# A change to a kernel

A Trainium2 kernel in Tile. Each change is traced through the code before it is run; then its result is given, and at the end why.

## The inputs

From the reference program:

~~~python
D_MODEL = 2048
BATCH = 1
SEQ = 256
DEPTH = 1
HEAD_DIM = 128
N_HEADS = D_MODEL // HEAD_DIM
N_KV_HEADS = 4
ROPE_DIM = HEAD_DIM // 4
ROPE_THETA = 500000.0
N_IDX_HEADS = 16
IDX_DIM = 64
IDX_ROPE_DIM = IDX_DIM // 4
TOPK_MAX = 256
Q_BLOCK = 128
D_RNN = (4 * D_MODEL // 3) // 256 * 256
LRU_BLOCKS = 16
LRU_BLOCK = D_RNN // LRU_BLOCKS
CONV_WIDTH = 4
LRU_C = 8.0
D_FF = (8 * D_MODEL // 3 + 255) // 256 * 256
LN_EPS = 1e-5
DN_ALPHA = (2.0 * DEPTH) ** 0.25
DN_BETA = (8.0 * DEPTH) ** -0.25
IN_WIDTHS = (N_HEADS * HEAD_DIM, N_KV_HEADS * HEAD_DIM, N_KV_HEADS * HEAD_DIM,
             N_IDX_HEADS * IDX_DIM, IDX_DIM, N_IDX_HEADS, D_RNN, D_RNN, 2 * D_MODEL)
IN_TOTAL = sum(IN_WIDTHS)
kernel_name = "hybrid_dsa_rglru_macaron_deepnorm"
_drawn_inputs = setup_inputs
def setup_inputs(seed: int = 0) -> dict:
    key = jax.random.key(seed)
    ks = jax.random.split(key, 24)
    f32 = jnp.float32
    L = DEPTH
    def nrm(k, shape, fan_in, mult=1.0):
        return jax.random.normal(k, shape, f32) * (fan_in ** -0.5) * mult
    def gain(k):
        return 1.0 + 0.02 * jax.random.normal(k, (L, D_MODEL), f32)
    def bias(k, n):
        return 0.02 * jax.random.normal(k, (L, n), f32)
    u = jax.random.uniform(ks[13], (L, D_RNN), f32, minval=0.9, maxval=0.999)
    s = u ** (1.0 / LRU_C)
    lru_lambda = jnp.log(s) - jnp.log1p(-s)
    return {
        "x": jax.random.normal(ks[0], (BATCH, SEQ, D_MODEL), f32),
        "positions": jnp.tile(jnp.arange(SEQ, dtype=jnp.int32)[None, :], (BATCH, 1)),
        "ffn1_w_in": nrm(ks[1], (L, D_MODEL, 2 * D_FF), D_MODEL),
        "ffn1_w_out": nrm(ks[2], (L, D_FF, D_MODEL), D_FF, DN_BETA),
        "ln1_g": gain(ks[3]),
        "ln1_b": bias(ks[4], D_MODEL),
        "w_in": nrm(ks[5], (L, D_MODEL, IN_TOTAL), D_MODEL),
        "conv_w": nrm(ks[6], (L, CONV_WIDTH, D_RNN), CONV_WIDTH),
        "conv_b": bias(ks[7], D_RNN),
        "lru_wa": nrm(ks[8], (L, LRU_BLOCKS, LRU_BLOCK, LRU_BLOCK), LRU_BLOCK),
        "lru_ba": bias(ks[9], D_RNN),
        "lru_wx": nrm(ks[10], (L, LRU_BLOCKS, LRU_BLOCK, LRU_BLOCK), LRU_BLOCK),
        "lru_bx": bias(ks[11], D_RNN),
        "lru_lambda": lru_lambda,
        "w_attn_branch": nrm(ks[12], (L, N_HEADS * HEAD_DIM, D_MODEL), N_HEADS * HEAD_DIM),
        "w_rnn_branch": nrm(ks[14], (L, D_RNN, D_MODEL), D_RNN),
        "w_out": nrm(ks[15], (L, D_MODEL, D_MODEL), D_MODEL, DN_BETA),
        "ln2_g": gain(ks[16]),
        "ln2_b": bias(ks[17], D_MODEL),
        "ffn2_w_in": nrm(ks[18], (L, D_MODEL, 2 * D_FF), D_MODEL),
        "ffn2_w_out": nrm(ks[19], (L, D_FF, D_MODEL), D_FF, DN_BETA),
        "ln3_g": gain(ks[20]),
        "ln3_b": bias(ks[21], D_MODEL),
    }
def setup_inputs(seed=0):
    import zlib
    import numpy as np
    out = dict(_drawn_inputs(seed))
    spreads = {}
    factors = {'ln1_g': 2.724,
     'conv_b': 4.052,
     'lru_ba': 45.345,
     'lru_bx': 34.224,
     'ln2_g': 2.877,
     'ln2_b': 2.797,
     'ln3_g': 8.268,
     'ln3_b': 7.957}
    for name, (base, spread) in spreads.items():
        noise = np.random.default_rng([zlib.crc32(name.encode()), seed]).standard_normal(out[name].shape)
        drawn = base * np.exp(spread * noise) if base else spread * noise
        out[name] = __import__('jax').numpy.asarray(drawn.astype(out[name].dtype))
    for name, factor in factors.items():
        out[name] = (out[name] * factor).astype(out[name].dtype)
    return out
~~~

## The kernel

This version passes the check below. Parts that the changes do not touch are left out, as marked.

~~~python
from collections import deque
from contextlib import ExitStack
import concourse.bass as bass
import concourse.tile as tile
from concourse import mybir
from concourse._compat import with_exitstack
F32 = mybir.dt.float32
F32R = mybir.dt.float32r
I32 = mybir.dt.int32
AF = mybir.ActivationFunctionType
OP = mybir.AluOpType
AX = mybir.AxisListType.X
P = 128
S = 256
D = 2048
FF = 5632
NK = D // P
NKF = FF // P
NBK = NKF // 2
SEGS = ((0, 2), (2, 6), (6, 10), (10, 14), (14, 18), (18, 22))
NH = 16
NKV = 4
NIH = 16
RNN = 2560
NR = RNN // P
EPS = 1e-5
ALPHA = 2.0 ** 0.25
THETA = 500000.0
TOPK = 64
NEG = -1e30
TAKEN = -3e38
ATT_SCALE = 128.0 ** -0.5
WI_SCALE = 16.0 ** -0.5 * 64.0 ** -0.5
LRU_C = 8.0
GRP = 4
TPG = NR // GRP
TAIL, HEAD = 32, 128
LRU_COLS = (0, 512, 256, 256, 256 + 10 * 128)
COLS = {}
_n = 0
for _k, _w in (("ln1_g", NK), ("ln1_b", NK), ("ln2_g", NK), ("ln2_b", NK), ("conv_w", 4 * NR),
               ("conv_b", NR), ("ba", NR), ("bx", NR), ("lam", NR)):
    COLS[_k] = (_n, _w)
    _n += _w
NCOLS = _n
LAG = 2
U_BUFS = 53
Z_BUFS = 1
T_BUFS = 8
RAW_BUFS = 4
RAWF_BUFS = 2
WS_BUFS = 1
HL_BUFS = 5
AHEAD = 4
LOADS = 4
FORMS = ("p1q3", "p2", "q5p7", "q4p6")
PIECE = 1024
FAST = (0, 1, 2, 3)
BANKS = {"c": (0, 1), "p1q3": (2, 0), "p2": (0,), "q5p7": (3,), "q4p6": (1, 2)}
FAST_A = (2, 3)
def block_plan(chunks, fills, lead=2, n=4, late=True):
    plain = [("c", k) for q in range(n) if q not in chunks for k in (4 * q, 4 * q + 2)]
    forms = [(f, q) for q in chunks for f in FORMS]
    rest = ["o"] * fills
    plan = [(rest.pop(), 0) for _ in range(min(lead, fills))] + plain[:1]
    plain = plain[1:]
    slow = []
    while plain or rest:
        for which in (plain, rest) if late else (rest, plain):
            if which:
                p = which.pop(0)
                slow.append((p, 0) if p == "o" else p)
    if not forms:
        return plan + slow
    step = len(forms) / (len(slow) + 1)
    n = 0
    for i, f in enumerate(forms):
        plan.append(f)
        while len(slow) > n and i + 1 >= (n + 1) * step:
            plan.append(slow[n])
            n += 1
    return plan
FOUR = (9, 12, 15, 18, 21)
def layer_plans():
    three = (1, 2, 3)
    plans = [block_plan((), 0)] * 2
    plans += [block_plan((1, 3), 2, 0)] + [block_plan(three, 2, 2, late=False)] * 3
    for n in range(6, NBK):
        plans.append(block_plan(FAST if n in FOUR else three, 4, 3))
    return plans
FILLS = [(g, nb, 2 * p) for g, (b0, b1) in enumerate(SEGS[:-1]) for nb in range(4) for p in range(b1 - b0)]
PLANS = layer_plans()
PLAN_A = block_plan(FAST_A, 0, 0)
GATE_FAST = ((3,), (3,), (3,), FAST_A, FAST_A, FAST_A, (), ())
YA_FAST = ((), (0, 1), (0, 1), (0, 1))
YR_FAST = ((0, 1), (0, 1), (0,), (0,))
MG_FAST = ((), (0, 1), (0, 1))
YA_FORMS = (0, 1)
YR_FORMS = (0, 1)
MG_FORMS = (0, 1)
LAG_MG = (7, 4)
A_ORDER = (6, 7, None, 4, 5, 0, 1, 2, 3)
assert sum(f == "o" for p in PLANS for f, _ in p) == len(FILLS)
OUT_LAST = ([(nb, k) for nb in (0, 1) for k in (0, 2, 4)] + [(nb, 6) for nb in (0, 1)]
            + [(nb, k) for nb in (2, 3) for k in (0, 2, 4, 6)])
LAG_T = (7, 6)
LAG_LN = 3
WIDE = 2
LAG_ROPE = 6
class Weights:
    def __init__(self, nc, pool, pieces, on_piece):
        self.nc, self.pool, self.on_piece = nc, pool, on_piece
        self.fast_pool = None
        self.wide = None
        self.pieces = pieces
        self.raw = {}
        self.sums = {}
        self.hl = {}
        self.loaded = 0
        self.split = 0
        self.cur = -1
        self.limit = None
        self.off = 0
    def key(self, i):
        ap, form = self.pieces[i]
        return id(ap) if form else i
    def size(self, i):
        ap, form = self.pieces[i]
        return ap.shape[1] if not form else 512 if form == "p2" else PIECE
    def load_to(self, i, between=None):
        nc = self.nc
        while self.loaded <= min(i, len(self.pieces) - 1):
            ap, form = self.pieces[self.loaded]
            k = self.key(self.loaded)
            if k not in self.raw:
                n = ap.shape[1]
                if form:
                    t = self.fast_pool.tile([P, 2 * PIECE], F32, name=f"rf{self.loaded}", tag="rf", bufs=RAWF_BUFS)
                else:
                    t = self.pool.tile([P, PIECE], F32, name=f"raw{self.loaded}", tag="raw", bufs=RAW_BUFS)
                self.raw[k] = t
                if between:
                    between(self.loaded)
                if self.loaded:
                    nc.sync.dma_start(t[:, :n], ap)
                else:
                    nc.sync.dma_start(t[:, :n // 2], ap[:, :n // 2])
                    nc.sync.dma_start(t[:, n // 2:n], ap[:, n // 2:])
            self.loaded += 1
    def operand(self, k, form):
        v = self.nc.vector
        b = self.raw[k].rearrange("p (r j c) -> p j r c", r=2, j=4)
        if form == "p1q3":
            t = self.fast_pool.tile([P, PIECE], F32, name=f"ws{self.split}", tag="ws", bufs=WS_BUFS)
            t = self.sums[k] = t.rearrange("p (f r c) -> p f r c", f=2, r=2)
            v.tensor_tensor(t, b[:, 0:4:3], b[:, 1:2].to_broadcast([P, 2, 2, 256]), op=OP.add)
            return b[:, 0:4:3]
        t = self.sums[k]
        if form == "p2":
            v.tensor_tensor(b[:, 1], t[:, 1], b[:, 0], op=OP.add)
            return b[:, 2:3]
        if form == "q5p7":
            v.tensor_tensor(b[:, 0], b[:, 1], b[:, 2], op=OP.add)
            return t
        del self.sums[k]
        return b[:, 0:2]
    def split_to(self, i, step=PIECE):
        nc = self.nc
        while self.split <= min(i, len(self.pieces) - 1):
            form = self.pieces[self.split][1]
            self.load_to(self.split)
            k = self.key(self.split)
            if self.split >= len(self.pieces) - WIDE:
                h, l = ([self.wide() for _ in range(2)] for _ in range(2))
                for c in range(2):
                    src = self.raw[k][:, c * 512:(c + 1) * 512]
                    nc.scalar.activation(h[c], src, AF.Copy)
                    nc.vector.tensor_tensor(l[c], src, h[c], op=OP.subtract)
                self.hl[self.split] = (h, l)
                del self.raw[k]
                self.split += 1
                continue
            h = self.pool.tile([P, PIECE], F32R, name=f"wh{self.split}", tag="wh", bufs=HL_BUFS)
            l = self.pool.tile([P, PIECE], F32R, name=f"wl{self.split}", tag="wl", bufs=HL_BUFS)
            n = self.size(self.split)
            if form:
                parts = [(self.operand(k, form), *(x[:, :n].rearrange("p (f r c) -> p f r c", r=2, c=256)
                                                   for x in (h, l)))]
            else:
                parts = [tuple(x[:, q:min(n, q + step)] for x in (self.raw[k], h, l)) for q in range(0, n, step)]
            for src, hp, lp in parts:
                nc.scalar.activation(hp, src, AF.Copy)
                self.last = nc.vector.tensor_tensor(lp, src, hp, op=OP.subtract)
            self.hl[self.split] = (h, l)
            if form in (None, FORMS[-1]):
                del self.raw[k]
            self.split += 1
    def unit(self, n):
        if self.cur < 0 or self.off == self.size(self.cur):
            self.hl.pop(self.cur, None)
            self.cur += 1
            self.off = 0
            self.load_to(self.cur + AHEAD + LOADS)
            self.split_to(self.limit or self.cur + AHEAD)
            self.on_piece(self.size(self.cur) * (1 if self.pieces[self.cur][1] else 2))
        h, l = self.hl[self.cur]
        o = self.off
        self.off += n
        assert self.off <= self.size(self.cur)
        if self.cur >= len(self.pieces) - WIDE:
            return h[o // 512], l[o // 512]
        return h[:, o:o + n], l[:, o:o + n]
class Background:
    def __init__(self):
        self.lanes = {}
    def add(self, lane, gen, width=1, pace=0):
        self.lanes.setdefault(lane, [deque(), [], width, pace, 0])[0].append(gen)
    def step(self, work=2 * PIECE):
        for lane in list(self.lanes):
            queue, active, width, pace, saved = self.lanes[lane]
            self.lanes[lane][4] = saved + work
            if saved + work < pace:
                continue
            self.lanes[lane][4] = max(0, saved + work - pace) if pace else 0
            for g in list(active):
                if next(g, StopIteration) is StopIteration:
                    active.remove(g)
            if len(active) < width and queue:
                g = queue.popleft()
                if next(g, StopIteration) is not StopIteration:
                    active.append(g)
    def busy(self, lane):
        return lane in self.lanes and bool(self.lanes[lane][0] or self.lanes[lane][1])
    def drain(self, *lanes):
        while any(self.busy(l) for l in lanes):
            self.step()
class Lazy:
    def __init__(self, n, per, make, ahead=1):
        self.n, self.per, self.make, self.ahead = n, per, make, ahead
        self.tiles = []
        self.made = 0
        self.halves = None
    def __len__(self):
        return self.n
    def __getitem__(self, k):
        while self.made < min(self.n // self.per, k // self.per + 1 + self.ahead):
            self.tiles += self.make(self.made)
            self.made += 1
        return self.tiles[k]
@with_exitstack
def tile_layer(ctx, tc, x_fm, x_tm, pos, f1a, f1o, wA, wki, wB, wG, lru, wab, wrb, wo, f2a, f2o,
               cols_d, ln1_g, ln1_b, ln2_g, ln2_b, ln3_g, ln3_b, out):
    nc = tc.nc
    pool = ctx.enter_context(tc.tile_pool(name="sb", bufs=1))
    spill = ctx.enter_context(tc.tile_pool(name="dr", bufs=1, space=bass.MemoryType.DRAM))
    psum = ctx.enter_context(tc.tile_pool(name="ps", bufs=1, space=bass.MemoryType.PSUM))
    ctx.enter_context(tc.manual_schedule(engines={mybir.EngineType.PE, mybir.EngineType.SP, mybir.EngineType.Pool}))
    V, A, T, G = nc.vector, nc.scalar, nc.tensor, nc.gpsimd
    count = [0]
    def name(s):
        count[0] += 1
        return f"{s}{count[0]}"
    def U(s="u", dt=F32):
        return pool.tile([P, 512], dt, name=name(s), tag="u", bufs=U_BUFS)
    def UHL(s):
        return U(s, F32R).rearrange("p (a t) -> p a t", a=2)
    def T1(s="t"):
        return lane[0].tile([P, S], F32, name=name(s), tag="t", bufs=T_BUFS)
    def SM(n, s="s", dt=F32):
        return pool.tile([P, 32], dt, name=name(s), tag="sm", bufs=21)[:, :n]
    def C(shape, s, dt=F32):
        return pool.tile(shape, dt, name=s)
    def MM():
        return psum.tile([P, 512], F32, name=name("mm"), tag="mm", bufs=4)
    def BP():
        return psum.tile([P, 512], F32, name=name("bp"), tag="bp", bufs=4)
    bg = Background()
    pieces = []
    def plain(aps):
        for ap in aps:
            for o in range(0, ap.shape[1], PIECE):
                pieces.append((ap[:, o:min(ap.shape[1], o + PIECE)], None))
    def block_pieces(ap, plan, fills=None, fo=None):
        chunk = {}
        for f, k in plan:
            if f == "c":
                pieces.append((ap[:, k * 512:k * 512 + PIECE], None))
            elif f == "o":
                g, nb, k = next(fills)
                k += 2 * SEGS[g][0]
                pieces.append((fo[nb][:, k * 512:k * 512 + PIECE], None))
            else:
                if k not in chunk:
                    chunk[k] = ap[:, k * 2048:(k + 1) * 2048]
                pieces.append((chunk[k], f))
    def ffn_pieces(fa, fo):
        fills = iter(FILLS)
        for n, plan in enumerate(PLANS):
            block_pieces(fa[n], plan, fills, fo)
        for nb, k in OUT_LAST:
            k += 2 * SEGS[-1][0]
            plain([fo[nb][:, k * 512:k * 512 + PIECE]])
    ffn_pieces(f1a, f1o)
    for i, b in enumerate(A_ORDER):
        if b is None:
            plain([wki])
        elif i == 0:
            plain([wA[b]])
        else:
            block_pieces(wA[b], PLAN_A)
    RX, RG = 0, NR
    for b in range(6):
        block_pieces(wG[b], block_plan(GATE_FAST[b], 0, 0))
    for b in range(4):
        block_pieces(wab[b], block_plan(YA_FAST[b], 0, 0))
    for i in range(NR + LAG):
        if i < NR:
            plain([wB[RX + i], wB[RG + i]])
        if i >= LAG:
            g, c = divmod(i - LAG, TPG)
            o = sum(LRU_COLS[:c])
            if LRU_COLS[c]:
                plain([lru[g][:, o:o + LRU_COLS[c]]])
    for b in range(6, 8):
        block_pieces(wG[b], block_plan(GATE_FAST[b], 0, 0))
    for b in range(4):
        block_pieces(wrb[b], block_plan(YR_FAST[b], 0, 0, NR // 4))
    for nb in range(3):
        block_pieces(wo[nb], block_plan(MG_FAST[nb], 0, 0))
    plain([wo[3]])
    ffn_pieces(f2a, f2o)
    W = Weights(nc, pool, pieces, bg.step)
    W.wide = lambda: U("wd", F32R)
    W.fast_pool = ctx.enter_context(tc.tile_pool(name="f1", bufs=1))
    lane, first_home, shared = [None], {}, ExitStack()
    def share(which):
        shared.close()
        p = shared.enter_context(tc.tile_pool(name=name(which), bufs=1))
        lane[0] = p if which == "t" else None
        first_home.clear()
        if which == "s":
            first_home.update({0: p, 1: p})
    ctx.enter_context(shared)
    share("s")
    xraw = [U("x") for _ in range(NK // 2)]
    def load_x_fm(k2):
        nc.sync.dma_start(xraw[k2], x_fm[:, k2 * 512:(k2 + 1) * 512])
    def split_x(k2):
        r = []
        for c in range(2):
            src = xraw[k2][:, c * S:(c + 1) * S]
            hl = UHL("xs")
            A.activation(hl[:, 0], src, AF.Copy)
            V.tensor_tensor(hl[:, 1], src, hl[:, 0], op=OP.subtract)
            r.append(hl)
        return r
    xs = []
    W.load_to(3, load_x_fm)
    for k2 in range(4, NK // 2):
        load_x_fm(k2)
    cols = C([P, NCOLS], "cols")
    G.dma_start(cols, cols_d)
    posi = C([P, 2], "posi", I32)
    G.dma_start(posi, pos)
    jp = C([P, P], "jp", I32)
    G.iota(jp, pattern=[[1, P]], base=0, channel_multiplier=-1)
    invf = C([P, 16], "invf")
    for i in range(16):
        G.memset(invf[:, i:i + 1], float(THETA ** (-(2.0 * i) / 32)))
    mhalf = C([P, 1], "mhalf")
    G.memset(mhalf, -0.5)
    def col(k, i):
        o, w = COLS[k]
        return cols[:, o + i:o + i + 1]
    ident = C([P, P], "ident")
    tri = C([P, P], "tri")
    cs = C([P, 2, 16], "cs")
    sn = C([P, 2, 16], "sn")
    hba = C([P, NR], "hba")
    hbx = C([P, NR], "hbx")
    sp2 = C([P, NR], "sp2")
    def first_consts():
        V.tensor_scalar(ident, jp, 0.0, None, op0=OP.is_equal)
        yield
    def consts():
        V.tensor_scalar(tri, jp, 0.0, NEG, op0=OP.is_gt, op1=OP.mult)
        posf = SM(2)
        V.tensor_copy(posf, posi)
        yield
        ang = SM(32)
        for t in range(2):
            V.tensor_scalar(ang[:, t * 16:t * 16 + 16], invf, posf[:, t:t + 1], None, op0=OP.mult)
        yield
        for dst, turn, shift in ((sn, 0.0, 0.0), (cs, 0.25, 1.5707963267948966)):
            k = SM(32)
            r = SM(32)
            V.tensor_scalar(k, ang, 0.15915494309189535, turn, op0=OP.mult, op1=OP.add)
            V.tensor_scalar(k, k, 12582912.0, None, op0=OP.add)
            V.tensor_scalar(k, k, 12582912.0, None, op0=OP.subtract)
            V.scalar_tensor_tensor(r, k, -6.28125, ang, op0=OP.mult, op1=OP.add)
            V.scalar_tensor_tensor(r, k, -0.0019350051879882812, r, op0=OP.mult, op1=OP.add)
            yield
            V.scalar_tensor_tensor(r, k, -3.019916050195849e-07, r, op0=OP.mult, op1=OP.add)
            V.tensor_scalar(r, r, shift, None, op0=OP.add)
            V.tensor_scalar(r, r, 3.1415925, -3.1415925, op0=OP.min, op1=OP.max)
            A.activation(dst.rearrange("p a b -> p (a b)"), r, AF.Sin)
            yield
        o, w = COLS["ba"]
        V.tensor_scalar(hba, cols[:, o:o + w], 0.5, None, op0=OP.mult)
        o, w = COLS["bx"]
        V.tensor_scalar(hbx, cols[:, o:o + w], 0.5, None, op0=OP.mult)
        o, w = COLS["lam"]
        lam = cols[:, o:o + w]
        y = SM(NR)
        ya = SM(NR)
        n = SM(NR)
        yield
        V.tensor_scalar(y, lam, -1.0, 0.0, op0=OP.mult, op1=OP.max)
        V.tensor_scalar(n, lam, -1.0, None, op0=OP.mult)
        V.tensor_tensor(ya, lam, n, op=OP.max)
        V.tensor_scalar(ya, ya, 86.0, None, op0=OP.min)
        V.tensor_scalar(n, ya, 1.4426950408889634, 12582912.0, op0=OP.mult, op1=OP.add)
        V.tensor_scalar(n, n, 12582912.0, None, op0=OP.subtract)
        yield
        r = SM(NR)
# ... lines 426 to 459 left out
    def later(gen, ins):
        while True:
            with tc.issue_after(ins):
                if next(gen, StopIteration) is StopIteration:
                    return
            yield
    def left(src, forms, k):
# ... lines 467 to 473 left out
        if k in first_home:
            h, l = (first_home[0].tile([P, 512], F32R, name=name("s0"), tag="s0", bufs=4) for _ in range(2))
# ... lines 476 to 478 left out
        V.tensor_tensor(l, s, h, op=OP.subtract)
        forms[k] = h, l
    def left_x(forms):
        for q in FAST:
            for k in (2 * q, 2 * q + 1):
                left((xraw[k][:, :S], xraw[k][:, S:]), forms, k)
                yield
    def left_later(src, forms, k):
        yield
        left(src, forms, k)
    def left_again(x, forms, chunks):
        for k in (2 * q + r for q in chunks for r in range(2)):
            f = [T1(), T1()]
            for c in range(2):
                V.tensor_tensor(f[c], x[2 * k + c][:, 0], x[2 * k + c][:, 1], op=OP.add)
            yield
            left(f, forms, k)
            yield
    xf = {}
    bg.add("main", later(first_consts(), W.last.ins))
    bg.add("main", later(left_x(xf), W.last.ins))
    Y = [[None] * 4 for _ in range(2)]
    def load_x():
        for _ in range(4):
            yield
        for nb in range(4):
            for t in range(2):
                Y[t][nb] = U("y")
                nc.sync.dma_start(Y[t][nb], x_tm[t * P:(t + 1) * P, nb * 512:(nb + 1) * 512])
            yield
        for nb in range(4):
            for t in range(2):
                A.activation(Y[t][nb], Y[t][nb], AF.Copy, scale=ALPHA)
                yield
    bg.add("y", load_x())
    def row(v, nb, s):
        t = U(s)
        G.dma_start(t, bass.AP(tensor=v.tensor, offset=v.offset + nb * 512, ap=[[0, P], [1, 512]]))
        return t
# ... lines 518 to 531 left out
    def mmB(ps, x, w, first, last):
        T.matmul(ps, w[0], x.rearrange("p a t -> p (a t)"), start=first, stop=False)
        T.matmul(ps[:, :S], w[1], x[:, 0], start=False, stop=last)
    def blockB(x):
        ps = MM()
        for k in range(len(x)):
            mmB(ps, x[k], W.unit(P), k == 0, k == len(x) - 1)
        return ps
    def three(ps, xh, xl, w, start, stop):
        T.matmul(ps, xh, w[0], start=start, stop=False)
        T.matmul(ps, xh, w[1], start=False, stop=False)
        T.matmul(ps, xl, w[0], start=False, stop=stop)
    def tokens(ps, x, t, w, start, stop):
        three(ps, x[:, 0, t * P:(t + 1) * P], x[:, 1, t * P:(t + 1) * P], w, start, stop)
    def eager(x, ps):
        ln, x.halves = x.halves, None
        base = W.cur + 1
        W.limit = base + AHEAD
        ws = []
        for k in range(8):
            if k == 6:
                ln.half(1)
            ws.append(W.unit(512))
            tokens(ps[0], ln.first[k], 0, ws[k], k == 0, False)
        for k in range(8):
            tokens(ps[1], x[k], 1, ws[k], k == 0, False)
            if k % 2:
                W.split_to(base + AHEAD + 1 + k // 2)
        W.limit = None
    def blockF(x, forms, plan, fill):
        c = e = None
        first, last = {}, {}
        for i, (f, k) in enumerate(plan):
            for b in BANKS.get(f, ()):
                first.setdefault(b, i)
                last[b] = i
        skip = 0
        if getattr(x, "halves", None):
            c = [MM(), MM()]
            eager(x, c)
            skip = 4
        for i, (form, k) in enumerate(plan):
            if i < skip:
                continue
            if form == "o":
                fill()
                continue
            if not c:
                c = [MM(), MM()]
            start, stop = ([f.get(b) == i for b in range(4)] for f in (first, last))
            if form == "c":
                for j in (k, k + 1):
                    w = W.unit(512)
                    for t in range(2):
                        tokens(c[t], x[j], t, w, start[t] and j == k, stop[t] and j > k)
                continue
            if not e:
                e = [BP(), BP()]
            c11, c12, c21 = c[0][:, :S], c[0][:, S:], c[1][:, :S]
            p1, p6, p7, q5 = e[0][:, :S], e[0][:, S:], e[1][:, :S], e[1][:, S:]
            fs = [forms[2 * k + r] for r in range(2)]
            def xop(i, t):
                return [tuple(x[4 * k + 2 * r + i][:, a, t * P:(t + 1) * P] for a in range(2)) for r in range(2)]
            def sop(i):
                return [tuple(v[:, i * P:(i + 1) * P] for v in fs[r]) for r in range(2)]
            def run(ps, ops, start, stop):
                for r in range(2):
                    three(ps, *ops[r], W.unit(S), start and r == 0, stop and r == 1)
            if form == "p1q3":
                run(p1, xop(0, 0), start[2], stop[2])
                run(c12, sop(3), start[0], stop[0])
            elif form == "p2":
                run(c11, xop(1, 0), start[0], stop[0])
            elif form == "q5p7":
                run(q5, sop(0), start[3], False)
                run(p7, sop(2), False, stop[3])
            else:
                run(c21, xop(1, 1), start[1], stop[1])
                run(p6, sop(1), start[2], stop[2])
        return c, e
    def blockA(x, finish=None, lag=0, ln=None):
        ps = [MM(), MM()]
        n = len(x)
        def half(t, k, w):
            tokens(ps[t], x[k], t, w, k == 0, k == n - 1)
        k = 0
        if getattr(x, "halves", None):
            eager(x, ps)
            k = 8
        lead = 2 * lag
        ranges = [(k, k + 2) for k in range(k, n, 2)]
        if finish:
            ranges = ranges[:-lag] + [(n - lead, n)]
        for k0, k1 in ranges:
            ws = []
            for k in range(k0, k1):
                ws.append(W.unit(512))
                half(0, k, ws[-1])
            if finish and k1 == n:
                finish(ps)
            for k in range(k0, k1):
                if ln and k == n - 2:
                    ln.half(0)
                half(1, k, ws[k - k0])
        return ps
    def sumB(ps):
        t = T1()
        A.activation(t, ps[:, S:], AF.Copy)
        s = T1()
        V.tensor_tensor(s, ps[:, :S], t, op=OP.add)
        return s
    def split(dst, f):
        A.activation(dst[:, 0], f, AF.Copy)
        V.tensor_tensor(dst[:, 1], f, dst[:, 0], op=OP.subtract)
    stats = {}
    def new_stats(widths=(24, 24)):
        stats["st"] = [SM(30, "st")[:, :n] for n in widths]
    def y_add(ps, nb, t):
        y = Y[t][nb]
        V.scalar_tensor_tensor(y, ps[t], 0.5, y, op0=OP.mult, op1=OP.add)
        V.bn_stats(stats["st"][t][:, nb * 6:nb * 6 + 6], y)
    class Norm:
        last = False
        def chain(self, t):
            if t == 0:
                self.mv, self.r = [], []
            mv, ve, r = SM(2), SM(1), SM(1)
            V.bn_aggr(mv, stats["st"][t])
            V.tensor_scalar(ve, mv[:, 1:2], EPS, None, op0=OP.add)
            G.tensor_tensor(r, ve, mhalf, op=OP.pow)
            self.mv.append(mv[:, 0:1])
            self.r.append(r)
    class InnerNorm(Norm):
        def __init__(self, gk, bk, fast, after):
            self.gk, self.bk, self.fast, self.after = gk, bk, fast, after
            self.hs = Lazy(NK, 4, self.block)
            self.forms = {}
            self.hs.halves = self
        def half(self, t):
            with tc.high_priority():
                self.emit(t)
        def emit(self, t):
            if t == 0:
                self.first = [UHL("hs") for _ in range(8)]
                self.f = [[U("f") for _ in range(2)] if nb in self.fast else None
                          for nb in range(2)]
            for nb in range(2):
# ... lines 679 to 691 left out
                if t == 1 and self.f[nb]:
                    for c2, f in enumerate(self.f[nb]):
                        bg.add("left", left_later((f[:, :S], f[:, S:]), self.forms, 2 * nb + c2))
            if t == 1:
                self.hs.tiles = self.first
                self.hs.made = 2
        def norm(self, nb, t):
            y = Y[t][nb]
            V.tensor_scalar(y, y, self.mv[t], self.r[t], op0=OP.subtract, op1=OP.mult)
        def out(self, k, hl, f, src):
            A.activation(f, src, AF.Identity, scale=col(self.gk, k), bias=col(self.bk, k))
            split(hl, f)
        def block(self, nb):
            for t in range(2):
                self.norm(nb, t)
            hs = []
            for c2 in range(2):
                ps = BP()
# ... lines 710 to 715 left out
                for c in range(2):
                    hl = UHL("hs")
                    f = fs[:, c * S:(c + 1) * S] if fast else T1()
                    self.out(nb * 4 + c2 * 2 + c, hl, f, ps[:, c * S:(c + 1) * S])
                    hs.append(hl)
                if fast:
                    bg.add("left", left_later((fs[:, :S], fs[:, S:]), self.forms, 2 * nb + c2))
            if nb == 3:
                self.after()
            return hs
    class OuterNorm(Norm):
        last = True
        def __init__(self, g, b):
            self.g, self.b, self.rows = g, b, []
        def load(self):
            for v in (self.g, self.b):
                t = W.fast_pool.tile([P, D], F32, name=name("row"), tag="rf", bufs=RAWF_BUFS)
                G.tensor_copy(t[:, :1], stats["st"][1][:, 6:7])
                for o in range(0, D, PIECE):
                    G.dma_start(t[:, o:o + PIECE], bass.AP(tensor=v.tensor, offset=v.offset + o, ap=[[0, P], [1, PIECE]]))
                self.rows.append([t[:, nb * 512:(nb + 1) * 512] for nb in range(4)])
# ... lines 737 to 743 left out
            def first(t, nb):
                y = Y[t][nb]
                V.scalar_tensor_tensor(y, y, self.mv[t], self.rows[0][nb], op0=OP.subtract, op1=OP.mult)
            def second(t, nb, o=0, w=512):
                y = Y[t][nb][:, o:o + w]
                V.scalar_tensor_tensor(y, y, self.r[t], self.rows[1][nb][:, o:o + w], op0=OP.mult, op1=OP.add)
                leave(t, nb, o, w)
            def leave(t, nb, o=0, w=512):
                nc.sync.dma_start(out[t * P:(t + 1) * P, nb * 512 + o:nb * 512 + o + w], Y[t][nb][:, o:o + w])
# ... lines 753 to 758 left out
            def by_pe(nb, o=0, w=512):
                ps, y = sums[nb, o], Y[1][nb][:, o:o + w]
                T.matmul(ps, diag, y, start=False, stop=True)
                A.activation(y, ps, AF.Copy)
# ... lines 763 to 774 left out
    def last_blocks(x, done):
        n = len(x)
        def stats_of(*a):
            with tc.high_priority():
                done(*a)
# ... lines 780 to 797 left out
        for h in range(2):
# ... lines 799 to 802 left out
            with tc.high_priority():
                V.scalar_tensor_tensor(y, d[1 + h][:, :S], 0.5, y, op0=OP.mult, op1=OP.add)
                V.bn_stats(stats["st"][1][:, 18 + 6 * h:24 + 6 * h], y)
    def out_product(x, ln, forms=None, pair=False):
        def done(nb, ps, t):
            y_add(ps, nb, t)
            if nb == 3:
                ln.chain(t)
        def end(ps, t):
            with tc.high_priority():
                done(3, ps, t)
        if not pair:
            ready = ()
        else:
            ready = [[MM(), MM()] for _ in range(2)]
            for nb, k0 in OUT_LAST[:8]:
# ... lines 819 to 822 left out
                if k0 == 6:
                    for t in range(2):
                        done(nb, ready[nb], t)
                    if nb == 1 and ln.last:
                        ln.load()
        if ln.last:
            last_blocks(x, done)
            ln.finish()
            return
        for nb in range(len(ready), 4):
            if nb == 3:
                ps = blockA(x, lambda ps: end(ps, 0), LAG_LN, ln)
                end(ps, 1)
            else:
                ps, e = blockF(x, forms, block_plan(MG_FAST[nb] if forms is not None else (), 0, 0, len(x) // 4), None)
                if e:
                    ps = joined(ps, e)
                for t in range(2):
                    done(nb, ps, t)
    def ffn(x, forms, ln):
        def gate(c, e, g, i, lag, plain):
            z = W.fast_pool.tile([P, 4 * S], F32, name=name("z"), tag="z", bufs=Z_BUFS)
# ... lines 845 to 875 left out
        def fill():
# ... lines 877 to 883 left out
            if k0 + 2 == len(g[s]):
                for t in range(2):
                    u = W.fast_pool.tile([P, 512], F32, name=name("yd"), tag="yd", bufs=2)
                    A.activation(u, open_ps[t], AF.Copy, scale=0.5)
                    G.dma_start(Y[t][nb], u, accum_op=OP.add)
        for s, (b0, b1) in enumerate(SEGS):
            for n in range(b0, b1):
                c, e = blockF(x, forms, PLANS[n], fill)
                task = gate(c, e, g[s], 2 * (n - b0), LAG_T[n == NBK - 1], ("c", 0) in PLANS[n])
                with tc.high_priority():
                    next(task)
                bg.add("gate", task)
        new_stats((24, 30) if ln.last else (24, 24))
        if not ln.last:
            share("t")
            bg.add("main", later(consts(), W.last.ins))
        out_product(g[-1], ln, pair=True)
    away = [[spill.tile([P, 512], F32, name=name("ys")) for _ in range(4)] for _ in range(2)]
    def put_away():
        for nb in range(4):
            for t in range(2):
                G.dma_start(away[t][nb], Y[t][nb])
    ln = InnerNorm("ln1_g", "ln1_b", FAST_A, put_away)
    ffn(xs, xf, ln)
    hs = ln.hs
    qT, kT, v, qiT = [None] * 8, [None] * 2, [None] * 2, [None] * 4
    kiT = C([P, S], "kiT")
# ... lines 911 to 920 left out
        sb = s[:, None, :].to_broadcast([P, nh, half])
        V.tensor_tensor(a, t1, cb, op=OP.mult)
        V.tensor_tensor(b, t2, sb, op=OP.mult)
        V.tensor_tensor(d, t2, cb, op=OP.mult)
        V.tensor_tensor(e, t1, sb, op=OP.mult)
        V.tensor_tensor(t1, a, b, op=OP.subtract)
        V.tensor_tensor(t2, d, e, op=OP.add)
    def idx_tab(tab, t):
        return tab[:, t].rearrange("p (a b) -> p a b", b=2)[:, :, 0]
    def heads_T(stg, dst, d0, half):
        for t in range(2):
            vw = stg[t].rearrange("p (h d) -> p h d", d=P if half == 16 else 64)
            if half == 16:
                rope(vw, 16, cs[:, t], sn[:, t])
            else:
                rope(vw, 8, idx_tab(cs, t), idx_tab(sn, t))
            yield
        for _ in range(LAG_ROPE):
            yield
        for c2 in range(2):
            ps = BP()
            for c in range(2):
                for t in range(2):
                    T.transpose(ps[:, c * S + t * P:c * S + (t + 1) * P],
                                stg[t][:, (2 * c2 + c) * P:(2 * c2 + c + 1) * P], ident)
            yield
            u = U("hT")
            A.activation(u, ps, AF.Copy)
            dst[d0 + c2] = u
        yield
    def stage(ps):
        r = []
        for t in range(2):
            u = U("stg")
            A.activation(u, ps[t], AF.Copy)
            r.append(u)
        return r
    def joined(c, e):
        s = [U("stg") for _ in range(2)]
        p1, p6, p7, q5 = e[0][:, :S], e[0][:, S:], e[1][:, :S], e[1][:, S:]
        A.activation(s[0][:, :S], p1, AF.Copy)
        V.tensor_tensor(s[0][:, S:], s[0][:, :S], p6, op=OP.add)
        V.tensor_tensor(s[1][:, :S], s[0][:, S:], p7, op=OP.add)
        V.tensor_tensor(s[0][:, S:], q5, s[0][:, S:], op=OP.subtract)
        V.tensor_tensor(s[1][:, S:], q5, s[1][:, :S], op=OP.subtract)
        for t in range(2):
            V.tensor_tensor(s[t], s[t], c[t], op=OP.add)
        return s
    def ki_task(s):
        ps = BP()
        for t in range(2):
            T.transpose(ps[:, t * P:(t + 1) * P], s[:, t * P:(t + 1) * P], ident)
        yield
        k2 = T1("k2")
        for t in range(2):
            A.activation(k2[:, t * P:t * P + 64], ps[:, t * P:t * P + 64], AF.Copy)
            V.tensor_scalar(wi[:, t], ps[:, t * P + 64:t * P + 80], WI_SCALE, None, op0=OP.mult)
        for t in range(2):
            rope(k2[:, t * P:t * P + 64].rearrange("p (h d) -> p h d", h=1), 8, idx_tab(cs, t), idx_tab(sn, t))
            V.tensor_copy(k2[:, t * P + 64:(t + 1) * P], k2[:, t * P:t * P + 64])
        for _ in range(LAG_ROPE):
            yield
        ps = BP()
        for t in range(2):
            T.transpose(ps[:, t * P:(t + 1) * P], k2[:, t * P:(t + 1) * P], ident)
        yield
        A.activation(kiT, ps[:, :S], AF.Copy)
    def indexer(t):
        nk = (t + 1) * P
        sc = score[t]
        for u in range(4):
            pss = [BP(), BP()]
            for i in range(2):
                for c in range(2):
                    T.matmul(pss[i][:, c * S:c * S + nk],
                             qiT[u][64 * i:64 * i + 64, c * S + t * P:c * S + (t + 1) * P],
                             kiT[64 * i:64 * i + 64, :nk], start=True, stop=True)
            yield
            rls = []
            for i in range(2):
                rl = U("rl")
                if nk == S:
                    A.activation(rl, pss[i], AF.Relu)
                else:
                    for c in range(2):
                        A.activation(rl[:, c * S:c * S + nk], pss[i][:, c * S:c * S + nk], AF.Relu)
                rls.append(rl)
            yield
            for h in range(4 * u, 4 * u + 4):
                w = wi[:, t, h:h + 1]
                src = rls[h % 2][:, (h // 2 % 2) * S:(h // 2 % 2) * S + nk]
                if h == 0:
                    V.tensor_scalar(sc, src, w, None, op0=OP.mult)
                else:
                    V.scalar_tensor_tensor(sc, src, w, sc, op0=OP.mult, op1=OP.add)
        yield
        V.tensor_tensor(sc[:, t * P:], sc[:, t * P:], tri, op=OP.add)
        m8 = SM(8)
        for i in range(TOPK // 8):
            V.max(m8, sc)
            V.match_replace(sc, m8, sc, TAKEN)
            if i % 2:
                yield
        bt = bias[:, t * P:t * P + nk]
        V.tensor_scalar(bt, sc, TAKEN, NEG, op0=OP.not_equal, op1=OP.mult)
        V.tensor_tensor(bt[:, t * P:], bt[:, t * P:], tri, op=OP.add)
        done.add(t)
    ya = [None] * NH
    done = set()
    def head(h):
        g = h // (NH // NKV)
        while len(done) < 2 or kT[1] is None or v[1] is None or qT[h // 2] is None:
            yield
        q = qT[h // 2][:, (h % 2) * S:(h % 2 + 1) * S]
        k = kT[g // 2][:, (g % 2) * S:(g % 2 + 1) * S]
        ps = BP()
        T.matmul(ps[:, :P], q[:, :P], k[:, :P], start=True, stop=True)
        T.matmul(ps[:, P:3 * P], q[:, P:], k, start=True, stop=True)
        yield
        s = U("s")[:, :3 * P]
        V.scalar_tensor_tensor(s, ps[:, :3 * P], ATT_SCALE, bias, op0=OP.mult, op1=OP.add)
        nm = SM(2)
        sm = SM(2)
        part = (s[:, :P], s[:, P:])
        for t in range(2):
            V.tensor_reduce(nm[:, t:t + 1], part[t], axis=AX, op=OP.max, negate=True)
        yield
        for t in range(2):
            A.activation(part[t], part[t], AF.Exp, bias=nm[:, t:t + 1], accum_out=sm[:, t:t + 1])
        yield
        V.reciprocal(sm, sm)
        for t in range(2):
            V.tensor_scalar(part[t], part[t], sm[:, t:t + 1], None, op0=OP.mult)
        yield
        ps = BP()
        for c in range(3):
            T.transpose(ps[:, c * P:(c + 1) * P], s[:, c * P:(c + 1) * P], ident)
        yield
        pT = U("pT")[:, :3 * P]
        A.activation(pT, ps[:, :3 * P], AF.Copy)
        yield
        ps = BP()
        T.matmul(ps[:, :S], v[0][:, g * P:(g + 1) * P], pT[:, :S], start=True, stop=False)
        T.matmul(ps[:, P:S], v[1][:, g * P:(g + 1) * P], pT[:, S:], start=False, stop=True)
        yield
        hl = UHL("ya")
        A.activation(hl[:, 0], ps[:, :S], AF.Copy)
        V.tensor_tensor(hl[:, 1], ps[:, :S], hl[:, 0], op=OP.subtract)
        ya[h] = hl
    for i, b in enumerate(A_ORDER):
        if b is None:
            bg.add("rope", ki_task(sumB(blockB(hs))))
            for t in range(2):
                bg.add("rope", indexer(t))
            continue
        stg = stage(blockA(hs)) if i == 0 else joined(*blockF(hs, ln.forms, PLAN_A, None))
        if b >= 6:
            bg.add("rope", heads_T(stg, qiT, (b - 6) * 2, 8))
        elif b == 5:
            v[0], v[1] = stg
        elif b == 4:
            bg.add("qk", heads_T(stg, kT, 0, 16))
        else:
            bg.add("qk", heads_T(stg, qT, 2 * b, 16))
    def token_tiles():
        return [[spill.tile([P, 512], F32, name=name("gd")) for _ in range(2)] for _ in range(4)]
    ga, gr = token_tiles(), token_tiles()
    gate_forms = ln.forms
    ln = None
    def product(x, forms, fast):
        c, e = blockF(x, forms, block_plan(fast, 0, 0, len(x) // 4), None)
        return (joined(c, e), True) if e else (c, False)
    def gate_block(b):
        s, own = product(hs, gate_forms, GATE_FAST[b])
        dst = (ga + gr)[b]
        for t in range(2):
            u = s[t] if own else U("gt")
            A.activation(u, s[t], AF.Tanh, scale=0.5)
            G.dma_start(dst[t], u)
    def fetch(src):
        r = []
        for t in range(2):
            u = U("gf")
            G.dma_start(u, src[t])
            r.append(u)
        return r
    for h in range(NH):
        bg.add("head", head(h), 4, 2 * PIECE)
    for b in range(6):
        gate_block(b)
    bg.drain("rope", "qk", "head")
    gate_forms, ya_forms = None, {}
    bg.add("left", left_again(ya, ya_forms, YA_FORMS))
    got = fetch(ga[0])
    for nb in range(4):
        g, got = got, fetch(ga[nb + 1]) if nb < 3 else None
        s, _ = product(ya, ya_forms, YA_FAST[nb])
        for t in range(2):
            V.scalar_tensor_tensor(g[t], g[t], 1.0, s[t], op0=OP.add, op1=OP.mult)
            G.dma_start(ga[nb][t], g[t])
    ya = ya_forms = g = s = None
    yr = [None] * NR
    def recur(g, tiles):
        for xg, vw in tiles:
            A.activation(vw[:, S:], vw[:, :S], AF.Identity, bias=1.0)
        for xg, vw in tiles:
            A.activation(vw[:, :S], vw[:, :S], AF.Sqrt)
        yield
        for c, (xg, vw) in enumerate(tiles):
            p1, gl, s, w = xg[:, :S], xg[:, S:], vw[:, :S], vw[:, S:]
            V.reciprocal(w, w)
            yield
            V.tensor_tensor(s, s, w, op=OP.mult)
            V.tensor_tensor(p1, p1, s, op=OP.mult)
            A.activation(w, w, AF.Copy, scale=2.0, bias=-1.0)
            yield
            V.tensor_tensor_scan(s, w, p1, 0.0, op0=OP.mult, op1=OP.add)
            V.tensor_tensor(p1, s, gl, op=OP.mult)
            yield
            hl = UHL("yr")
            split(hl, p1)
            yr[g * TPG + c] = hl
            yield
    def mm3(ps, x, w, first, last):
        T.matmul(ps[:, :S], w[0], x[:, 0], start=first, stop=False)
        T.matmul(ps[:, :S], w[0], x[:, 1], start=False, stop=False)
        T.matmul(ps[:, :S], w[1], x[:, 0], start=False, stop=last)
    def block3(x):
        ps = MM()
        for k in range(len(x)):
            mm3(ps, x[k], W.unit(P), k == 0, k == len(x) - 1)
        return ps[:, :S]
    xgs, xcs, tiles = {}, [], {}
    open_heads = None
    def gates(i, ps):
        vw = U("vw")
        r, t = T1(), T1()
        A.activation(r, ps[:, :S], AF.Tanh, scale=0.5, bias=hba[:, i:i + 1])
        A.activation(t, ps[:, S:], AF.Tanh, scale=0.5, bias=hbx[:, i:i + 1])
        A.activation(vw[:, :S], r, AF.Tanh, scale=sp2[:, i:i + 1], bias=sp2[:, i:i + 1])
        V.scalar_tensor_tensor(xgs[i][:, :S], t, 1.0, xgs[i][:, :S], op0=OP.add, op1=OP.mult)
        tiles[i] = xgs[i], vw
    for j in range(NR + LAG):
        if j < NR:
            s = block3(hs)
            xg = U("xg")
            xc = xg[:, :S]
            A.activation(xc, s, AF.Identity, scale=col("conv_w", 3 * NR + j), bias=col("conv_b", j))
            for tap in (2, 1, 0):
                sh = 3 - tap
                V.scalar_tensor_tensor(xc[:, sh:], s[:, :S - sh], col("conv_w", tap * NR + j), xc[:, sh:],
                                       op0=OP.mult, op1=OP.add)
            hl = UHL("xc")
            split(hl, xc)
            xgs[j] = xg
            xcs.append(hl)
            A.activation(xg[:, S:], block3(hs), AF.Gelu_apprx_tanh)
        if j >= LAG:
            i = j - LAG
            g, c = divmod(i, TPG)
            xg = xcs[g * TPG:(g + 1) * TPG] if c else None
            if c == 1:
                open_heads = [BP() for _ in range(4)]
                ws = [W.unit(P) for _ in range(2)]
                for m in range(2):
                    for wi_, xi in ((0, 0), (0, 1), (1, 0)):
                        for b in range(4):
                            rows = slice(b * TAIL, (b + 1) * TAIL)
                            T.matmul(open_heads[b][:, m * S:(m + 1) * S], ws[m][wi_][rows], xg[0][rows, xi],
                                     start=m == 0 and wi_ == 0 and xi == 0, stop=False)
            if c:
# ... lines 1192 to 1205 left out
    gate_block(7)
    hs = None
    got = fetch(gr[0]), fetch(ga[0])
    bg.drain("rec")
# ... lines 1210 to 1235 left out
    new_stats()
    ln = InnerNorm("ln2_g", "ln2_b", FAST, lambda: bg.add("main", residual(ln2_g, ln2_b)))
    out_product(mg, ln, mg_forms)
    mg = mg_forms = None
    share("s")
    ffn(ln.hs, ln.forms, OuterNorm(ln3_g, ln3_b))
def _layout(x, positions, ffn1_w_in, ffn1_w_out, ln1_g, ln1_b, w_in, conv_w, conv_b, lru_wa, lru_ba,
            lru_wx, lru_bx, lru_lambda, w_attn_branch, w_rnn_branch, w_out, ln2_g, ln2_b, ffn2_w_in,
            ffn2_w_out, ln3_g, ln3_b):
    import numpy as np
    def c(a):
        return np.ascontiguousarray(a)
    def f_in(w):
        return c(w.reshape(NK, P, 2, NBK, 256).transpose(3, 1, 0, 2, 4)).reshape(NBK, P, NK * 512)
    def f_out(w):
        return c(w.reshape(NKF, P, 4, 512).transpose(2, 1, 0, 3)).reshape(4, P, NKF * 512)
    def a_blocks(w):
        n = w.shape[1] // 512
        nk = w.shape[0] // P
        return c(w.reshape(nk, P, n, 512).transpose(2, 1, 0, 3)).reshape(n, P, nk * 512)
    def b_blocks(w):
        nk, n = w.shape[0] // P, w.shape[1] // P
        v = w.reshape(nk, P, n, P).transpose(2, 0, 1, 3).reshape(nk * n // 16, 16, P, P)
        return c(v.transpose(0, 2, 1, 3)).reshape(nk * n // 16, P, 2048)
# ... lines 1260 to 1280 left out
    def pc(vec, n):
        return vec.reshape(n, P).T
# ... lines 1283 to 1285 left out
    return dict(
        x_fm=c(x[0].reshape(S, NK, P).transpose(2, 1, 0)).reshape(P, NK * S), x_tm=c(x[0]),
        pos=c(positions[0].reshape(2, P).T),
        f1a=f_in(ffn1_w_in[0]), f1o=f_out(ffn1_w_out[0]), wA=a_blocks(w[:, :4096]),
        wki=c(ki.reshape(NK, P, P).transpose(1, 0, 2)).reshape(P, 2048), wB=b_blocks(np.concatenate([rx, rg], 1)),
        wG=a_blocks(w[:, 9296:]),
# ... lines 1292 to 1295 left out
def kernel(**inputs):
# ... lines 1297 to 1301 left out
    args = [nc.dram_tensor(k, a.shape, mybir.dt.from_np(a.dtype), kind="ExternalInput").ap()
            for k, a in arrays.items()]
    args.append(nc.dram_tensor("out", (S, D), F32, kind="ExternalOutput").ap())
# ... lines 1305 to 1309 left out
~~~

## The check

Each version is built for the chip and then run in the instruction-level simulator with its race detector on. The run must end, and the outputs must be finite and agree with the reference within bounds. A version can fail by a data race, a semaphore race, a deadlock, NaN or inf, wrong values, a read of memory that it has not written, or a refusal by the build. The simulator fills memory that was never written with NaN and refuses most reads of bytes that still belong to an earlier tile. Tile gives a tile its slot at its first write; tiles of one tag take their slots in the order in which the code first writes them, while other ready work may be reordered; a deadlock over slots is found when the kernel is built. The race detector takes semaphore waits and drains, with what follows from them, as order. Queue order serves between TensorE's matmuls and transposes, except in the row-tile case below; on another engine it does not order a compute instruction's write after an earlier compute instruction's read, whatever the distance. It also counts as data races, when nothing orders them, two engines on one PSUM bank and 32-partition quadrant, reads included; two matmuls from different row tiles of one tiling mode into one bank and quadrant; and two Pool instructions in which different Q7 cores both read or both write the same 16 partitions, the cores being counted from each operand's start partition. A wait on an engine's compute instruction covers its earlier compute instructions. Most reads of SBUF or PSUM bytes last written under another tensor's name are refused, padding included.

## Change 1, to the kernel above

~~~diff
--- before.py
+++ after.py
@@ -90,8 +90,8 @@
     return plans
 FILLS = [(g, nb, 2 * p) for g, (b0, b1) in enumerate(SEGS[:-1]) for nb in range(4) for p in range(b1 - b0)]
 PLANS = layer_plans()
-PLAN_A = block_plan(FAST_A, 0, 0)
-GATE_FAST = ((3,), (3,), (3,), FAST_A, FAST_A, FAST_A, (), ())
+PLAN_A = [block_plan(FAST_A[b in (1, 2, 3):], 0, 0) for b in range(8)]
+GATE_FAST = (FAST_A,) * 6 + ((), ())
 YA_FAST = ((), (0, 1), (0, 1), (0, 1))
 YR_FAST = ((0, 1), (0, 1), (0,), (0,))
 MG_FAST = ((), (0, 1), (0, 1))
@@ -307,7 +307,7 @@
         elif i == 0:
             plain([wA[b]])
         else:
-            block_pieces(wA[b], PLAN_A)
+            block_pieces(wA[b], PLAN_A[b])
     RX, RG = 0, NR
     for b in range(6):
         block_pieces(wG[b], block_plan(GATE_FAST[b], 0, 0))
@@ -1073,7 +1073,7 @@
             for t in range(2):
                 bg.add("rope", indexer(t))
             continue
-        stg = stage(blockA(hs)) if i == 0 else joined(*blockF(hs, ln.forms, PLAN_A, None))
+        stg = stage(blockA(hs)) if i == 0 else joined(*blockF(hs, ln.forms, PLAN_A[b], None))
         if b >= 6:
             bg.add("rope", heads_T(stg, qiT, (b - 6) * 2, 8))
         elif b == 5:
~~~

### Trace

1. Hunks.
- Hunk 1: `PLAN_A` becomes a list of 8 plans, chunks `FAST_A[b in (1, 2, 3):]`; `GATE_FAST[0..2]` go from `(3,)` to `(2, 3)`. Touches the weight piece list, tags `rf`, `ws`, `raw`, `wh`, `wl`, PSUM tags `mm`, `bp`, `ln.forms` keys 4 to 7.
- Hunk 2: producer side, `block_pieces(wA[b], PLAN_A[b])`.
- Hunk 3: consumer side, `blockF(hs, ln.forms, PLAN_A[b], None)`.

2. Values. A bool slices as 0 or 1: b = 1, 2, 3 give `(3,)`; b = 0, 4, 5, 6, 7 give `(2, 3)`. `A_ORDER` is 6 (plain, `i == 0`), 7, None, 4, 5, 0, 1, 2, 3; None is caught by `if b is None` on both sides before indexing. `GATE_FAST` keeps 8 entries. The `(3,)` plan moves from gate blocks 0-2 to wA blocks 1-3, and `(2, 3)` the other way.

3. Plans by hand. `(3,)`: plain = c0, c2, c4, c6, c8, c10; plan starts c0; slow has 5; step = 4/6. After p1q3 (i+1 = 1): 1 ≥ 0.67 adds c2; 1.33 fails. After p2: 1.33 and 2.0 add c4, c6. After q5p7: 2.67 adds c8. After q4p6: 3.33 adds c10. All six placed. `(2, 3)`: c0, slow c2, c4, c6, step 2: c0, p1q3(2), p2(2), c2, q5p7(2), q4p6(2), c4, p1q3(3), p2(3), c6, q5p7(3), q4p6(3). Each covers k = 0..15 once.

4. Do producer and consumer agree? Both walk `A_ORDER` with the same `PLAN_A[b]`; gates use `block_plan(GATE_FAST[b], 0, 0)` with n = 4 against `len(x) // 4` = 4. Units: "c" two of 512 = 1024; p1q3, q5p7, q4p6 four of 256; p2 two of 256 = 512, matching `size`. `wA` and `wG` both come from `a_blocks`, k-major with 512 columns, so one layout serves either plan.

5. PSUM start flags in `(3,)`. Index 0 c0 starts c[0] and c[1]. p1q3 at 1: `first[2]` = 1 starts p1 in e[0]; c12 accumulates, `start[0]` false. q5p7 at 6 starts e[1]; p7 has start False, finds bits cleared by q5's start and overwrites. q4p6 at 8: p6 likewise overwrites in e[0]. The Trainium skill, "PSUM — Partial Sum Buffer", states this idiom: a start clears the bits of the whole bank, later groups on disjoint columns overwrite. All writes span 128 partitions. c10 at 9 closes c[0], c[1]. `e` is set, so `joined(*...)` has its operand for b = 1, 2, 3. In `(2, 3)` the second chunk accumulates onto bits set by the first.

6. Are forms 4, 5 alive for gate blocks 0-2? `fs = [forms[2 * k + r] ...]` needs keys 4-7. `InnerNorm("ln1_g", "ln1_b", FAST_A, ...)` is unchanged, and wA block 7 reads all four earlier. `gate_forms = ln.forms` holds until `gate_forms, ya_forms = None, {}` after `for b in range(6)`. Last readers are still gate block 5, so lifetimes in tag `u` are unchanged. Part of `left` is not printed.

7. Slot cycles. `rf` has 2 slots, loaded 8 pieces ahead; splits run 4 ahead with 5 `wh` slots. Piece offsets from wA block 0 (pieces 0-11, rf at 1 and 7): b = 1 starts at 12 (rf 13, freed by the split of 20), b = 2 at 22 (rf 23), b = 3 at 32 (rf 33, freed at 40), gate 0 at 42 (rf 43, freed 47; rf 49). The load of 49 is emitted at cur 41 and needs the slot of 33, freed by split 40, emitted at cur 36. The load of 43 at cur 35 needs the slot of 23, freed by split 30 at cur 26. The load of 13 at cur 5 needs the slot of 1, freed by split 5 at cur 1. Every release precedes its load in program order. `ws` (1 slot) is freed at q5p7 before the next p1q3. In these blocks the `raw` tag sees at most 5 plain pieces in a window of 8 against 4 slots; a waiting load depends only on splits of earlier pieces, whose loads precede it on SP.

8. Background timing. Work per block: `(3,)` 6×2048 + 3584 = 15872; `(2, 3)` 8192 + 7168 = 15360; pieces 10 against 12. The sums over the nine blocks are equal, but `bg.step` calls before the `head` lane fall by 6. Does anything read an unfinished result? `head` spins on `while len(done) < 2 or kT[1] is None or v[1] is None or qT[h // 2] is None`; `bg.drain("rope", "qk", "head")` follows. Lane `rope` keeps width 1 and its order.

9. `bp` (4 slots) under new interleaving. A block holds 2. Heads, width 4, each hold a `BP()` for one step before its reader is emitted; `joined` releases e at block end. With gate 0-2 now of 12 pieces and e open from index 1, as in `(3,)`, the peak is the same kind: e's 2 plus background tiles, whose readers need no later matmul. The exact build schedule cannot be run on paper; `u` (53) peaks shift by a few steps. Pool sizes are unchanged, so no space sum.

10. Forecast. Indices, flags and operand lifetimes hold; ordering is generated by Tile and no new instruction kind appears. The riskiest new access is the read of forms 4, 5 in gate blocks 0-2, closed by `gate_forms = ln.forms` living through block 5. The residual risk is a slot deadlock on `bp` or `u` from shifted background steps. A pass is expected.

Verdict before the run: it passes the check (chance of passing: 82 in 100).

### Result

The version deadlocked.

~~~text
DeadlockException: Deadlock detected!
Tile rf505_10301 (needed by I-10302, InstDMACopy from kernel.py::145) is waiting for a slot of tag 'rf' of pool 'f1' (bufs=2); all of that tag's slots are held by rf493_9969, rf499_10121.
Tile ws499_10249 (needed by I-10250, InstTensorTensor from kernel.py::156) is waiting for a slot of tag 'ws' of pool 'f1' (bufs=1); all of that tag's slots are held by ws493_10063.
Tile bp575_10127 (needed by I-10128, InstMatmult from kernel.py::944) is waiting for a slot of tag 'bp' of pool 'ps' (bufs=4); all of that tag's slots are held by bp547_9859, bp548_9860, bp572_10097, bp574_10102.
Tile wh496_10159 (needed by I-10162, InstActivation from kernel.py::192) is waiting for a slot of tag 'wh' of pool 'sb' (bufs=5); all of that tag's slots are held by wh491_10020, wh492_10051, wh493_10061, wh494_10092, wh495_10123.
If the tiles on a line above must be live at the same time, raise bufs= for their tag or give some of them another tag.
  line 1305, in kernel: with tile.TileContext(nc) as tc:
~~~

## Trying a fix

Pieces 480-491 are gate block 0; its `e` holds bp547 and bp548. At piece 490 lane `head` opens bp572 (value product) and bp574 (transposes). Piece 491 brings 1024 work, below its pace 2048, so their readers come only in block 1. Lane `qk` still steps: `heads_T` of wA block 3 opens bp575, a fifth tile, ahead of the last matmuls. Those readers first write `u` tiles after `joined`'s, whose inputs need those matmuls: a cycle. wh496, ws499 and rf505 wait behind it. The `PLAN_A` and `GATE_FAST` lines moved the steps. One repair is to leave at most two background `bp` tiles at the end of any block that ends on `q4p6`. Four staggered heads alone reach three, at piece 503. Draining `qk` first and running three heads bounds every block; shifting steps would not.

~~~diff
--- before.py
+++ after.py
@@ -1105,6 +1105,7 @@
             r.append(u)
         return r
+    bg.drain("qk")
     for h in range(NH):
-        bg.add("head", head(h), 4, 2 * PIECE)
+        bg.add("head", head(h), 3, 2 * PIECE)
     for b in range(6):
         gate_block(b)
~~~

A head opens `bp` at steps 0, 4 and 6 and closes each one step later, with a successor starting on step 7. Three consecutive phases leave at most two tiles, four with `e`. The early drain runs between blocks, with no `e` open. The heads need about 43 lane steps against 45 in six gate blocks, and a drain follows anyway. Fewer heads lower the `u` and `sm` peaks. Left-out lines and later order waits remain the risk; a pass is likely. Chance of passing: 86 in 100.

The patched version passed the check.

The pass confirms that the two added limits together remove the cycle; neither was tested alone, and the patched version was not run on a chip. It cures the fault for the check, giving up a fourth overlapping head and the overlap of the last two `qk` tasks with gate block 0. "bounds every block" holds only for the gate blocks: the wA blocks still rely on timing.

## Why change 1 failed

The deciding rule is the check's: tiles of one tag are first written in code order, and here `manual_schedule` also fixes TensorE's order. Before the change, only timing protected these lines: 12-piece wA blocks put the last transposes at indices 8 and 9 of gate block 0. At index 8 one head bank was open, and by index 9 the last matmuls into `e` were already emitted.

On a chip. The build stops while the instructions are being ordered, so no program exists and nothing reaches a chip.

The trace in hindsight. Step 9 went wrong: "Heads, width 4, each hold a `BP()` for one step before its reader is emitted" and "background tiles, whose readers need no later matmul". The first holds only in steps of the paced `head` lane, not in pieces; the second is false. Neither was checked by running the lanes. Its "as in `(3,)`, the peak is the same kind" is false too: `(3,)` ends on a plain piece, after the last matmuls into `e`, while `(2, 3)` ends on `q4p6`, so the background step of its last piece comes before them.

Step 8 counted 6 fewer steps but asked only about unfinished results. It never followed lane `qk`, where `heads_T` takes 11 steps against 10 pieces and so starts at 450, 461, 472 and 483.

Step 9's "cannot be run on paper" gave up too early: no exact schedule is needed, since the printed yields and work sums give 2 + 2 + 1 = 5 tiles against 4 slots. The same count over heads alone shows that four of them would overfill the next gate block's end as well, so the patched version also lowers the lane's width.

Step 10 listed `bp` only as a residual risk and ranked the forms read above it. Steps 3 and 5, on the plans and start flags, hold.

To carry over. When a change alters how many pieces or how much work drive interleaved generators, step every lane by hand, pace included, and count the open tiles of each small PSUM tag at every piece. Where the count exceeds `bufs`, check whether the freeing readers write a tag whose earlier tiles depend on matmuls queued behind the waiting one.
